# A change to a kernel

A Trainium2 kernel in Tile for eight cores. Each change is traced through the code before it is run; then its result is given, and at the end why.

## The inputs

From the reference program:

~~~python
D_MODEL = 1024
BATCH = 1
SEQ = 512
DEPTH = 2
MLA_HEADS = 8
MLA_NOPE = 64
MLA_ROPE = 32
MLA_V = 64
MLA_QK = MLA_NOPE + MLA_ROPE
MLA_Q_RANK = 256
MLA_KV_RANK = 128
ROPE_THETA = 10000.0
Q_BLOCK = 128
MOBA_HEADS = 8
MOBA_HEAD_DIM = 64
MOBA_W = MOBA_HEADS * MOBA_HEAD_DIM
MOBA_BLOCK = 256
MOBA_TOPK = 3
MOBA_Q_CHUNK = 16
S5_GROUP = 16
S5_GROUPS = D_MODEL // S5_GROUP
S5_STATE = 64
S5_CHUNK = 128
DT_MIN = 1e-3
DT_MAX = 1e-1
D_FF = 4 * D_MODEL
EPS = 1e-6
N_EVEN = (DEPTH + 1) // 2
N_ODD = DEPTH // 2
IN_SIZES = [MLA_Q_RANK, MLA_KV_RANK, MLA_ROPE, MOBA_W, MOBA_W, MOBA_W]
IN_COLS = sum(IN_SIZES)
IN_SPLITS = [int(v) for v in np.cumsum(IN_SIZES)[:-1]]
MIX_WIDTH = MLA_HEADS * MLA_V + MOBA_W
kernel_name = "hybrid_mla_moba_s5_block"
~~~

The reference program's inputs, by name, type and shape, before any split over the cores:

~~~text
x: bfloat16 [1, 512, 1024]
mix_norm_g: bfloat16 [2, 1024]
ffn_norm_g: bfloat16 [2, 1024]
w_in: bfloat16 [1, 1024, 1952]
g_cq: bfloat16 [1, 256]
w_uq: bfloat16 [1, 256, 768]
g_ckv: bfloat16 [1, 128]
w_ukv: bfloat16 [1, 128, 1024]
g_qn_mla: bfloat16 [1, 96]
g_kn_mla: bfloat16 [1, 96]
g_qn_moba: bfloat16 [1, 64]
g_kn_moba: bfloat16 [1, 64]
w_o: bfloat16 [1, 1024, 1024]
lam_re: bfloat16 [1, 64, 64]
lam_im: bfloat16 [1, 64, 64]
log_dt: bfloat16 [1, 64]
b_re: bfloat16 [1, 64, 64, 16]
b_im: bfloat16 [1, 64, 64, 16]
c_re: bfloat16 [1, 64, 16, 64]
c_im: bfloat16 [1, 64, 16, 64]
d_skip: bfloat16 [1, 1024]
w_glu: bfloat16 [1, 1024, 2048]
w_ff1: bfloat16 [2, 1024, 4096]
w_ff2: bfloat16 [2, 4096, 1024]
~~~

## The kernel

This version passes the check below. Parts that the changes do not touch are left out, as marked.

~~~python
import numpy as np
import ml_dtypes
from concourse import mybir
import concourse.bass as bass
AF = mybir.ActivationFunctionType
ALU = mybir.AluOpType
AX = mybir.AxisListType
ET = mybir.EngineType
F32 = mybir.dt.float32
BF = mybir.dt.bfloat16
FH = mybir.dt.float16
ALL = ("core_a", "core_b", "hbm")
EPS = 1e-6
LN_EXP = "natural_log_exp_and_others"
GELU_TANH = "gelu_apprx_tanh_and_others"
def input_shard_spec():
    return {
        "w_uq": (None, None, ALL),
        "w_ukv": (None, None, ALL),
        "w_o": (None, None, ALL),
        "lam_re": (None, ALL, None),
        "lam_im": (None, ALL, None),
        "log_dt": (None, ALL),
        "b_re": (None, ALL, None, None),
        "b_im": (None, ALL, None, None),
# ... lines 26 to 32 stand in the diff
C_KS, C_K8, C_M4, C_ID, C_END = 0, 17, 81, 85, 213
def _constants():
    cf = np.zeros((128, C_END), np.float32)
    inv = (np.float32(10000.0) ** (-np.arange(16, dtype=np.float32) / np.float32(16))).astype(np.float32)
    ang = inv[:, None] * np.arange(512, dtype=np.float32)[None, :]
    c, s = np.cos(ang), np.sin(ang)
    ct = np.concatenate([c, c, -s, s]).astype(np.float32)
    p = np.arange(128)
    cf[:, C_KS:C_K8] = np.concatenate([np.arange(9), np.arange(8)[::-1]])[None, :]
    cf[:, C_K8:C_M4] = 8 * np.arange(64)[None, :]
    cf[:, C_M4:C_ID] = (p[:, None] // 32) == np.arange(4)[None, :]
    cf[:, C_ID:C_END] = np.eye(128)
    cb = np.zeros((128, 640), np.float32)
    cb[:, 0:128] = np.eye(128)
    cb[:, 128:256] = np.where(p[None, :] > p[:, None], -1e30, 0.0)
    cb[:, 256:384] = (p[:, None] % 32) == (p[None, :] % 32)
# ... lines 49 to 65 stand in the diff
            tc.psum_pool(name="ps", bufs=3) as pp:
# ... lines 67 to 73 stand in the diff
            buf("og", [128, 8, 256]), buf("xg0", [128, 8, 256]), buf("rv0", [128, 8, 256]),
            buf("gg", [128, 8, 256]), buf("xg1", [128, 8, 256]), buf("rv1", [128, 8, 256]),
            buf("fo", [128, 8, 2, 128]))
        st0, st1 = buf("st0", [8, 256], F32), buf("st1", [8, 256], F32)
        st2 = buf("st2", [128, 8, 2], F32)
        cg = qp.tile([128, 8, 2, 64], FH, name="cg", bufs=1)
        vg_ = qp.tile([128, 8, 64], FH, name="ckvg", bufs=1)
# ... lines 81 to 85 left out
        def send(dst, src, pat=None, a2a=False):
            sem = cc.sems[sem_i[0]]
            sem_i[0] += 1
            if a2a:
                inc = cc.remote_dma_broadcast_einops(dst, src, remote_sem=sem, rearrange=pat)
            else:
                inc = cc.remote_dma_broadcast_einops(dst, src, remote_sem=sem, repeat=pat)
# ... lines 93 to 99 stand in the diff
        V.memset(junk[:], 0.0)
        cb = wp.tile([128, 640], BF, name="cb")
        cf = wp.tile([128, C_END], F32, name="cf")
        gm = wp.tile([8, 128], BF, name="gm")
        gl = wp.tile([8, 128], BF, name="gl")
# ... lines 105 to 111 stand in the diff
        wuq = wp.tile([128, 2, 96], BF, name="wuq")
        wukv = wp.tile([128, 128], BF, name="wukv")
        Bd = [wp.tile([128, 4, 16], BF, name=f"Bd{i}") for i in range(2)]
        Cn = [wp.tile([128, 2, 64], BF, name=f"Cn{i}") for i in range(2)]
        mg = ins["mix_norm_g"]
# ... lines 117 to 132 stand in the diff
        for j in range(3):
            A.dma_start(out=wh[:, :, 64 * j:64 * j + 64],
                        in_=wi[:, bass.ds(apid * 64 + (416 + 512 * j), 64)].rearrange("(b p) c -> p b c", p=128))
        vpid = V.partition_id()
        G.dma_start(out=gt2[9:10, 0:64], in_=ins["g_qn_moba"][:, :])
        G.dma_start(out=gt2[10:11, 0:64], in_=ins["g_kn_moba"][:, :])
        G.dma_start(out=gt2[4:6, :], in_=ins["g_cq"][0].rearrange("(b p) -> b p", p=128))
        G.dma_start(out=gt2[6:7, :], in_=ins["g_ckv"][:, :])
# ... lines 141 to 154 stand in the diff
        BA = wp.tile([128, 2, 4, 8, 32], BF, name="BA")
        CA = wp.tile([128, 2, 4, 12, 32], BF, name="CA")
        V.memset(eps[:], EPS)
        V.memset(eps2[:], EPS * EPS)
        V.memset(onesf[:], 1.0)
        V.memset(epsf[:], EPS)
# ... lines 161 to 169 left out
        def gc(i):
            return gcol2[:, i:i + 1]
        def rsqrt_act(dst, src, scale=1.0, power=-0.5, bias=None):
            A.activation(dst, src, AF.Ln, bias=eps[0:dst.shape[0], :] if bias is None else bias, scale=scale)
            return A.activation(dst, dst, AF.Exp, scale=power)
        def dummies(n):
            scr = ps([128, 512], name="scr", tag="c")
            for _ in range(n):
                T.matmul(scr[:], lhsT=junk[:, 0:128], rhs=junk[:], start=True, stop=True)
# ... lines 179 to 182 left out
        xg = qp.tile([128, 8, 512], FH, name="xg", bufs=1)
        def x_tile(t):
            xps = ps([128, 8, 128], BF, "xps")
            for b in range(8):
                T.transpose(xps[:, b, :], xr[:, t, b * 128:(b + 1) * 128], identb)
            if t == 0:
                gm_t()
            V.tensor_tensor(xg[:, :, t * 128:(t + 1) * 128], xps[:], gcol[:, 0:8].unsqueeze(2).to_broadcast([128, 8, 128]),
# ... lines 191 to 197 stand in the diff
            V.tensor_scalar(dg[:, t], identb, ms4[:, t:t + 1], None, ALU.mult)
        pid = S.partition_id()
        S.dma_start(out=cso[:], in_=ct_d[:, bass.ds(pid * 64, 64)].rearrange("(k p) f -> p k f", p=32))
        S.dma_start(out=wuq[:], in_=ins["w_uq"][0].rearrange("(b p) c -> p b c", p=128))
        S.dma_start(out=wukv[:], in_=ins["w_ukv"][0])
        S.dma_start(out=CS[64:128, :], in_=ct_d[:, :])
        for i, bn in enumerate(("b_re", "b_im")):
# ... lines 205 to 211 stand in the diff
            for d in range(2):
                S.dma_start(out=Cn[i][:, d, :], in_=ins[cn_][0].rearrange("g o p -> (g o) p"))
        SCs = wp.tile([128, 2, 4, 17], F32, name="SCs")
        SC = wp.tile([128, 2, 4, 64], F32, name="SC")
        rtab = wp.tile([128, 2, 4, 32], F32, name="rtab")
        r8 = wp.tile([128, 4], F32, name="r8")
# ... lines 218 to 232 stand in the diff
        lr, li = gcol[:, 8:12], gcol[:, 12:16]
# ... lines 234 to 285 stand in the diff
            G.tensor_tensor(ak[:, 1], E[:], SCs[:, 0], ALU.mult)
            w = qp.tile([128, 2, 4], F32, name="w", bufs=1)
            nr = qp.tile([128, 4], F32, name="nr", bufs=1)
            G.tensor_scalar(nr[:], ak[:, 0, :, 1], -1.0, None, ALU.add)
            G.tensor_tensor(w[:, 0], nr[:], lr, ALU.mult)
            G.tensor_tensor(t4[:, 0], ak[:, 1, :, 1], li, ALU.mult)
            G.tensor_tensor(w[:, 0], w[:, 0], t4[:, 0], ALU.add)
# ... lines 293 to 303 left out
            G.tensor_tensor(wk[:, 1], wk[:, 1], t8[:, 1], ALU.add)
        def cprod(dst, a_, b_, k, o, G=G):
            sh = [128, 4, k, 16]
            av = [v.unsqueeze(2).to_broadcast(sh) for v in a_]
            bv = [v.unsqueeze(3).to_broadcast(sh) for v in b_]
            t1 = wp.tile([128, 4, 9, 16], F32, name="ct1", tag="ct1", bufs=1)
# ... lines 310 to 322 stand in the diff
                cp = ps([128, 128], BF, "cp", "b")
                T.transpose(cp[:], Cn[i][:].rearrange("p d f -> p (d f)"), identb)
                for g in range(2):
                    p = slice(64 * g, 64 * g + 64)
# ... lines 327 to 339 stand in the diff
                                        BA[:, ri, 2 * q2 + qq, 4 * sh:4 * sh + 4, :].rearrange("p s f -> p (s f)"), identb)
                    A.activation(TT[:, ri, 2 * q2:2 * q2 + 2], tps[:], AF.Copy)
        def tab_DE():
            dm = tp.tile([128, 4], BF, name="dm", bufs=1)
            V.tensor_scalar(dm[:], cf[:, C_M4:C_ID], gc(3), None, ALU.mult)
            dcp = ps([128, 4], name="dcp", tag="b")
# ... lines 346 to 359 left out
        Vt = ap.tile([128, 4, 128], BF, name="Vt")
        cT = qp.tile([128, 3, 64], FH, name="cT", bufs=1)
        kT = qp.tile([32, 64], FH, name="kT", bufs=1)
        rs4 = wp.tile([128, 4], F32, name="rs4")
        wo = wp.tile([128, 8, 128], BF, name="wo")
        w1, w2 = [], []
        for l in range(2):
            w1.append(wp.tile([128, 8, 512], BF, name=f"w1_{l}"))
            w2.append(wp.tile([128, 4, 1024], BF, name=f"w2_{l}"))
        wg = wp.tile([128, 8, 2, 128], BF, name="wg")
        def gate(t, src):
            V.tensor_copy(t, src)
# ... lines 372 to 387 left out
        def moba_qk(hh):
            p = ps([128, 256], name="qkp")
            for b in range(8):
                T.matmul(p[:], lhsT=wh[:, b, 0:128], rhs=xg[:, b, hh * 256:(hh + 1) * 256], start=b == 0, stop=b == 7)
            hBs[hh] = p
# ... lines 393 to 399 left out
        def moba_sq(hh):
            sq = qp.tile([128, 256], BF, name="sqm")
            A.activation(sq[:], hBs[hh][:], AF.Square, scale=0.125)
            return sq
        def moba_ss(hh, sq):
            p = ps([128, 256], name="ssm", tag="c")
            T.matmul(p[:], lhsT=onesb[:, 0:128], rhs=sq[:], start=True, stop=False)
            for t in range(2):
                T.matmul(p[:, t * 128:(t + 1) * 128], lhsT=epsf[:], rhs=dg[:, 2 * hh + t], start=False, stop=t == 1)
            rs = qp.tile([128, 256], F32, name="rsm")
            rsqrt_act(rs[:], p[:], bias=eps2[:])
            return rs
        def moba_n(hh, rs):
            cols = slice(hh * 256, (hh + 1) * 256)
            V.scalar_tensor_tensor(QT[0:64, 1, cols], hBs[hh][0:64], gq[0:64, 1:2], rs[0:64], ALU.mult, ALU.mult)
# ... lines 415 to 421 stand in the diff
                for b in range(8):
                    T.matmul(pc[0:m, j], lhsT=wsh[:, b, o:o + m], rhs=xo[:, b], start=b == 0, stop=b == 7)
            sq = qp.tile([128, 3, 64], BF, name="sqc", bufs=1)
            A.activation(sq[:], pc[:, 0:3], AF.Square)
            kr = qp.tile([32, 2, 64], F32, name="kr", bufs=1)
            V.tensor_tensor(kr[:], pc[0:32, 3:5], cso[:], ALU.mult)
            V.tensor_tensor(kr[:, 0], kr[:, 0], kr[:, 1], ALU.add)
            sp = ps([128, 3, 64], name="spc", tag="b")
# ... lines 430 to 433 left out
            rs = qp.tile([128, 3, 64], F32, name="rsc", bufs=1)
# ... lines 435 to 443 left out
        qks = {}
# ... lines 445 to 452 left out
        def mla_a(hh):
# ... lines 454 to 458 left out
            T.matmul(p[:, 1], lhsT=dup[:], rhs=kg[:, R4, :], start=False, stop=True)
            pv = ps([128, 2, 64], name="pv", tag="b")
            for t in range(2):
                T.matmul(pv[:, t], lhsT=vg_[:].rearrange("p r f -> p (r f)")[:, hh * 256 + t * 128:hh * 256 + (t + 1) * 128],
                         rhs=wukvg[:, 128:192], start=True, stop=True)
# ... lines 464 to 470 stand in the diff
            sp = ps([128, 2, 256], name="ssl", tag="c")
            for i in range(2):
# ... lines 473 to 478 stand in the diff
        on = ap.tile([128, 4, 128], BF, name="on")
        Ps, PTs, rinvs = {}, {}, {}
        def scores(h, i):
            n, k = (i + 1) * 128, (64 if h else 128)
            sp = ps([128, 512], name="sp")
            if i:
                T.matmul(sp[:, 0:i * 128], lhsT=QT[0:k, h, i * 128:n], rhs=KT[0:k, h, 0:i * 128], start=True, stop=True)
            T.matmul(sp[:, i * 128:n], lhsT=QT[0:k, h, i * 128:n], rhs=KT[0:k, h, i * 128:n], start=True, stop=False)
            T.matmul(sp[:, i * 128:n], lhsT=identb, rhs=cb[:, 128:256], start=False, stop=True)
            nm = ap.tile([128, 1], F32, name=f"nm{h}{i}")
            V.tensor_reduce(nm[:], sp[:, 0:n], AX.X, ALU.max, negate=True)
            P = ap.tile([128, 512], BF, name="P", tag="P", bufs=3)
            rsum = ap.tile([128, 1], F32, name=f"rsum{h}{i}")
            A.activation(P[:, 0:n], sp[:, 0:n], AF.Exp, bias=nm[:], accum_out=rsum[:])
            rinv = ap.tile([128, 1], F32, name=f"rinv{h}{i}")
            Ps[h, i], rinvs[h, i] = P, (rinv, rsum)
        def probs_t(h, i, act):
            n = (i + 1) * 128
            P = Ps[h, i]
            ptp = ps([128, 512], BF, "ptp", "c")
            for j in range(i + 1):
                T.transpose(ptp[:, j * 128:(j + 1) * 128], P[:, j * 128:(j + 1) * 128], identb)
            PT = ap.tile([128, 512], BF, name="PT", tag="PT", bufs=3)
            V.reciprocal(rinvs[h, i][0][:], rinvs[h, i][1][:])
            if act:
                A.activation(PT[:, 0:n], ptp[:, 0:n], AF.Copy)
            else:
                V.tensor_copy(PT[:, 0:n], ptp[:, 0:n])
            PTs[h, i] = PT
        def values(h, i):
            po = ps([128, 64], name="po", tag="b")
            for j in range(i + 1):
                T.matmul(po[:], lhsT=PTs[h, i][:, j * 128:(j + 1) * 128], rhs=Vt[:, j, 64 * h:64 * h + 64],
                         start=j == 0, stop=j == i)
            V.tensor_scalar(on[:, i, 64 * h:64 * h + 64], po[:], rinvs[h, i][0][:], None, ALU.mult)
        def attn_out(hh):
            op = ps([128, 256], BF, "op", "b")
            for t in range(2):
                T.transpose(op[:, t * 128:(t + 1) * 128], on[:, 2 * hh + t, :], identb)
            ob = ap.tile([128, 256], BF, name=f"ob{hh}")
            A.activation(ob[:], op[:], AF.Copy)
            send(og[hh][:], ob[:], "R p f -> S p R f")
        xo = qp.tile([128, 8, 64], FH, name="xo", bufs=1)
        dgo = qp.tile([128, 64], F32, name="dgo", bufs=1)
# ... lines 523 to 606 stand in the diff
        def stats_sq(xT_, hh):
            sq = tp.tile([128, 256], BF, name="sq")
            A.activation(sq[:], xT_[:, H(hh)], AF.Square)
            return sq
        def stats_send(sq, dst):
            sp = ps([1, 256], name="ssp", tag="b")
            T.matmul(sp[:], lhsT=ones1[:], rhs=sq[:], start=True, stop=True)
            sr = tp.tile([1, 256], F32, name="sr")
            V.tensor_copy(sr[:], sp[:])
            send(dst[:], sr[:], "R p f -> S (R p) f")
        def stats_row(src):
# ... lines 618 to 634 stand in the diff
            V.tensor_tensor(uT[:, 2 * m2:2 * m2 + 2, :], rl[:], rl[:], ALU.mult)
        def wo_step(hh):
            yp = ps([128, 256], name="yp", tag="b")
            for t in range(2):
                T.matmul(yp[:, t * 128:(t + 1) * 128], lhsT=xc[:, 2 * hh + t, :], rhs=identb, start=t == 0, stop=False)
            for r in range(8):
                T.matmul(yp[:], lhsT=wo[:, r, :], rhs=og[hh][:, r, :], start=False, stop=r == 7)
            pay = tp.tile([128, 256], BF, name="pay0")
            V.tensor_scalar(pay[:], yp[:], gc(1), None, ALU.mult)
            send(xg0[hh][:], pay[:], "R p f -> S p R f")
# ... lines 645 to 697 stand in the diff
                    for sh in range(2):
                        T.matmul(vp[:, ri, q, :], lhsT=TT[:, ri, q, sh, :], rhs=U[:, q, sh, :],
                                 start=sh == 0, stop=sh == 1)
            return U, vp
        def s5b(hh, vp):
            sin = SC[:, 0, :, hh * 32:32 + hh * 32].unsqueeze(1).to_broadcast([128, 2, 4, 32])
# ... lines 704 to 728 left out
        def s5y(hh, U):
# ... lines 730 to 740 left out
            gp = ps([128, 2, 4, 32], name="s5g", tag="b")
# ... lines 742 to 746 left out
        def gg_send(hh, gp):
            gt = tp.tile([128, 256], BF, name="gt")
            V.tensor_copy(gt[:], gp[:].rearrange("p a b c -> p (a b c)"))
            send(gg[hh][:], gt[:], "R p f -> S p R f")
        def glu_mm(hh):
            vg = ps([128, 2, 256], name="glu")
            for t in (1, 0):
                for r in range(8):
                    T.matmul(vg[:, t, :], lhsT=wg[:, r, t, :], rhs=gg[hh][:, r, :], start=r == 0, stop=r == 7)
            th = tp.tile([128, 256], F32, name="th", bufs=1)
            A.activation(th[:], vg[:, 1, :], AF.Tanh, scale=0.5)
            return vg, th
# ... lines 759 to 770 stand in the diff
            sp = ps([128, 2], name="ssp2", tag="b")
            for j in range(2):
                T.matmul(sp[:, j:j + 1], lhsT=sq[:, j * 128:(j + 1) * 128], rhs=ones1[:], start=True, stop=True)
# ... lines 774 to 780 stand in the diff
                         rhs=w2[1][:, m, dh * 512:(dh + 1) * 512], start=m == 0, stop=m == 3)
# ... lines 782 to 860 stand in the diff
        s5c(1, sc, U)
        gp = s5y(1, U)
        gg_send(1, gp)
        glu_stats(0)
        u0, p0 = new_u(), new_part()
        for m2 in range(2):
            ff1(1, xg1[0], u0, m2)
        vg, th = glu_mm(1)
        glu_out(1, vg, th)
# ... lines 870 to 888 stand in the diff
~~~

## The check

Each version is built for the chip and then run in the instruction-level simulator with its race detector on. The run must end, and the outputs must be finite and agree with the reference within bounds. A version can fail by a data race, a semaphore race, a deadlock, NaN or inf, wrong values, a read of memory that it has not written, or a refusal by the build. The simulator fills memory that was never written with NaN and refuses most reads of bytes that still belong to an earlier tile. Tile gives a tile its slot at its first write; tiles of one tag take their slots in the order in which the code first writes them, while other ready work may be reordered; a deadlock over slots is found when the kernel is built.

## Change 1, to the kernel above

~~~diff
--- before.py
+++ after.py
@@ -26,7 +26,6 @@
         "c_re": (None, ALL, None, None),
         "c_im": (None, ALL, None, None),
         "d_skip": (None, ALL),
-        "ffn_norm_g": (None, ALL),
         "w_ff1": (None, None, ALL),
         "w_ff2": (None, ALL, None),
     }
@@ -49,17 +48,18 @@
     cb[0:96, 384:512] = 1.0
     cb[0:32, 576:608] = np.eye(32)
     cb[0:32, 608:640] = np.eye(32)
-    return cf, cb.astype(ml_dtypes.bfloat16), ct
+    return cf, cb.astype(ml_dtypes.bfloat16), ct, np.eye(128).astype(ml_dtypes.bfloat16)
 def kernel(tc, ins, outs):
     nc = tc.nc
     MAN = {ET.PE, ET.Activation, ET.DVE, ET.Pool}
     V, A, G, T, S = nc.vector, nc.scalar, nc.gpsimd, nc.tensor, nc.sync
     out = outs[0][0]
     x = ins["x"][0]
-    cf_np, cb_np, ct_np = _constants()
+    cf_np, cb_np, ct_np, id_np = _constants()
     cf_d = nc.inline_tensor(cf_np, name="constf")
     cb_d = nc.inline_tensor(cb_np, name="constb")
     ct_d = nc.inline_tensor(ct_np, name="constt")
+    id_d = nc.inline_tensor(id_np, name="consti")
     def preload(name):
         tc.keep_in_program_order(A.preload_act_table_set(name))
     with tc.sbuf_pool(name="wts", bufs=1) as wp, tc.sbuf_pool(name="act", bufs=1) as ap, \
@@ -67,7 +67,7 @@
         qpool = tc.sbuf_pool(name="early", bufs=2)
         qp = qpool.__enter__()
         def ps(shape, dt=F32, name="ps", tag="a"):
-            return pp.tile(shape, dt, tag=tag, name=name, bufs=2 if tag == "c" else 3)
+            return pp.tile(shape, dt, tag=tag, name=name, bufs=4 if tag == "a" else 2)
         def buf(name, shape, dt=BF):
             return [ap.tile(shape, dt, name=f"{name}{h}") for h in range(2)]
         og, xg0, rv0, gg, xg1, rv1, fo = (
@@ -93,7 +93,6 @@
             cc.wait_inc(sem, inc, acquire=[dst])
         man = tc.manual_schedule(engines=MAN)
         man.__enter__()
-        preload(LN_EXP)
         xr = qp.tile([128, 4, 1024], BF, name="xr", bufs=1)
         xc = wp.tile([128, 4, 128], BF, name="xc")
         junk = wp.tile([128, 512], BF, name="junk")
@@ -105,7 +104,7 @@
         ldt = wp.tile([4, 2], BF, name="ldt")
         gt2 = wp.tile([32, 128], BF, name="gt2")
         gt3 = wp.tile([32, 128], BF, name="gt3")
-        CS = wp.tile([128, 512], F32, name="CS")
+        CS = qp.tile([128, 512], F32, name="CS", bufs=1)
         cso = wp.tile([32, 2, 64], F32, name="cso")
         wsh = qp.tile([128, 8, 448], BF, name="wsh", bufs=1)
         wh = qp.tile([128, 8, 192], BF, name="wh", bufs=1)
@@ -117,16 +116,23 @@
         wi = ins["w_in"][0]
         wi_sh = wi[:, 0:416].rearrange("(b p) c -> p b c", p=128)
         xt = x.rearrange("(t p) c -> p t c", p=128)
-        for t in range(4):
+        idn = wp.tile([128, 128], BF, name="idn")
+        identb = idn[:]
+        preload(LN_EXP)
+        S.dma_start(out=xr[:, 0], in_=xt[:, 0])
+        S.dma_start(out=idn[:], in_=id_d[:, :])
+        A.dma_start(out=gm[:], in_=mg[0].rearrange("(b p) -> b p", p=128))
+        S.dma_start(out=xr[:, 1], in_=xt[:, 1])
+        A.dma_start(out=ldt[:], in_=ins["log_dt"][0].rearrange("(q g) -> q g", g=2))
+        S.dma_start(out=gl[0:4, :], in_=ins["lam_re"][0].rearrange("(q g) p -> q (g p)", g=2))
+        S.dma_start(out=gl[4:8, :], in_=ins["lam_im"][0].rearrange("(q g) p -> q (g p)", g=2))
+        for t in range(2, 4):
             S.dma_start(out=xr[:, t], in_=xt[:, t])
-        A.dma_start(out=gm[:], in_=mg[0].rearrange("(b p) -> b p", p=128))
-        A.dma_start(out=cb[:], in_=cb_d[:, :])
-        A.dma_start(out=cf[:, 0:C_ID], in_=cf_d[:, 0:C_ID])
-        G.dma_start(out=ldt[:], in_=ins["log_dt"][0].rearrange("(q g) -> q g", g=2))
-        G.dma_start(out=gl[0:4, :], in_=ins["lam_re"][0].rearrange("(q g) p -> q (g p)", g=2))
-        G.dma_start(out=gl[4:8, :], in_=ins["lam_im"][0].rearrange("(q g) p -> q (g p)", g=2))
+        G.dma_start(out=cf[:, 0:C_ID], in_=cf_d[:, 0:C_ID])
+        G.dma_start(out=cb[:], in_=cb_d[:, :])
         V.memset(gt2[:], 0.0)
         V.memset(gt3[:], 0.0)
+        V.memset(CS[0:64, :], 1.0)
         for g in range(2):
             S.dma_start(out=wsh[:, 4 * g:4 * g + 4, 0:416], in_=wi_sh[:, 4 * g:4 * g + 4, :])
         apid = A.partition_id()
@@ -141,14 +147,13 @@
         for r, nm in ((7, "g_qn_mla"), (8, "g_kn_mla")):
             G.dma_start(out=gt2[r:r + 1, 0:96], in_=ins[nm][:, :])
             G.dma_start(out=gt2[r:r + 1, 96:128], in_=ins[nm][:, 64:96])
-        identb = cb[:, 0:128]
         identf = cf[:, C_ID:C_END]
         idh = wp.tile([128, 128], FH, name="idh")
         id4 = wp.tile([4, 4], F32, name="id4")
         eps = wp.tile([128, 1], F32, name="eps")
         eps2 = wp.tile([128, 1], F32, name="eps2")
-        onesf = wp.tile([128, 128], F32, name="onesf")
-        epsf = wp.tile([128, 128], F32, name="epsf")
+        onesf = qp.tile([128, 128], F32, name="onesf", bufs=1)
+        epsf = qp.tile([128, 128], F32, name="epsf", bufs=1)
         onesb = wp.tile([128, 384], BF, name="onesb")
         ones1 = wp.tile([128, 1], BF, name="ones1")
         ones8 = wp.tile([8, 128], F32, name="ones8")
@@ -191,7 +196,7 @@
                             ALU.mult)
         ms4 = wp.tile([128, 4], F32, name="ms4")
         dg = qp.tile([128, 4, 128], F32, name="dg", bufs=1)
-        jx = ap.tile([128, 1024], BF, name="jx", tag="P2", bufs=1)
+        jx = qp.tile([128, 1024], BF, name="jx", bufs=1)
         def x_ms(t):
             A.activation(jx[:], xr[:, t], AF.Square, scale=1.0 / 32, accum_out=ms4[:, t:t + 1])
         def x_dg(t):
@@ -205,7 +210,8 @@
             S.dma_start(out=Bd[i][:], in_=ins[bn][0].rearrange("(q g) p i -> (g p) q i", g=2))
         S.dma_start(out=cf[:, C_ID:C_END], in_=cf_d[:, C_ID:C_END])
         S.dma_start(out=gt3[0:1, :], in_=mg[1:2, bass.ds(pid * 128, 128)])
-        S.dma_start(out=gt3[1:3, :], in_=ins["ffn_norm_g"][:, :])
+        S.dma_start(out=gt3[1:2, :], in_=ins["ffn_norm_g"][0:1, bass.ds(pid * 128, 128)])
+        S.dma_start(out=gt3[8:16, :], in_=ins["ffn_norm_g"][1].rearrange("(b p) -> b p", p=128))
         S.dma_start(out=gt3[3:4, :], in_=ins["d_skip"][:, :])
         S.dma_start(out=xc[:], in_=x[:, bass.ds(pid * 128, 128)].rearrange("(t p) c -> p t c", p=128))
         for i, cn_ in enumerate(("c_re", "c_im")):
@@ -218,15 +224,12 @@
         E = wp.tile([128, 4, 17], F32, name="E")
         I2P, MAGIC = float(np.float32(1.0 / (2 * np.pi))), 12582912.0
         def angles(E_, pool, n, k, nm):
-            ph = pool.tile([128, 4, n], F32, name="ph" + nm, bufs=1)
             u = pool.tile([128, 2, 4, n], F32, name="u" + nm, bufs=1)
             m = pool.tile([128, 2, 4, n], F32, name="m" + nm, bufs=1)
-            E_.tensor_tensor(ph[:], aw[:, 1].unsqueeze(2).to_broadcast([128, 4, n]),
+            E_.tensor_tensor(u[:, 0], aw2[:].unsqueeze(2).to_broadcast([128, 4, n]),
                              k.unsqueeze(1).to_broadcast([128, 4, n]), ALU.mult)
-            E_.tensor_scalar(u[:, 0], ph[:], I2P, None, ALU.mult)
-            E_.tensor_scalar(u[:, 1], ph[:], I2P, 0.25, ALU.mult, ALU.add)
-            E_.tensor_scalar(m[:], u[:], MAGIC, None, ALU.add)
-            E_.tensor_scalar(m[:], m[:], MAGIC, None, ALU.subtract)
+            E_.tensor_scalar(u[:, 1], u[:, 0], 0.25, None, ALU.add)
+            E_.tensor_scalar(m[:], u[:], MAGIC, MAGIC, ALU.add, ALU.subtract)
             E_.tensor_tensor(u[:], u[:], m[:], ALU.subtract)
             return u
         dtx = qp.tile([4, 2, 64], F32, name="dtx", bufs=1)
@@ -234,52 +237,48 @@
         den = qp.tile([128, 4], F32, name="den", bufs=1)
         t4 = qp.tile([128, 2, 4], F32, name="t4", bufs=1)
         aw = wp.tile([128, 2, 4], F32, name="aw")
-        dummies(6)
+        aw2 = wp.tile([128, 4], F32, name="aw2")
+        dummies(4)
         x_tile(0)
+        V.tensor_copy(id4[:], identb[0:4, 0:4])
+        V.tensor_copy(idh[:], identb)
         x_ms(0)
+        A.activation(dtx[:], ldt[:].unsqueeze(2).to_broadcast([4, 2, 64]), AF.Exp)
         dummies(1)
         x_tile(1)
         x_ms(1)
-        dummies(1)
-        x_tile(2)
-        x_ms(2)
-        dummies(1)
-        x_tile(3)
-        A.activation(dtx[:], ldt[:].unsqueeze(2).to_broadcast([4, 2, 64]), AF.Exp)
-        x_ms(3)
-        V.tensor_copy(id4[:], identb[0:4, 0:4])
         glp = ps([128, 8], BF, "glp", "b")
         T.transpose(glp[:], gl[:], identb[0:8, 0:8])
         dps = ps([128, 4], name="dps", tag="b")
         T.matmul(dps[:], lhsT=dtx[:].rearrange("q g p -> q (g p)"), rhs=id4[:], start=True, stop=True)
-        for t in range(3):
-            x_dg(t)
+        x_tile(2)
+        x_ms(2)
         V.tensor_copy(gcol[:, 8:16], glp[:])
         V.tensor_tensor(aw[:, 0], lr, dps[:], ALU.mult)
         V.tensor_tensor(aw[:, 1], li, dps[:], ALU.mult)
-        x_dg(3)
+        V.tensor_scalar(aw2[:], aw[:, 1], I2P, None, ALU.mult)
         G.tensor_tensor(E[:], aw[:, 0].unsqueeze(2).to_broadcast([128, 4, 17]),
                         cf[:, C_KS:C_K8].unsqueeze(1).to_broadcast([128, 4, 17]), ALU.mult)
         us = angles(G, qp, 17, cf[:, C_KS:C_K8], "s")
         for g in range(2):
             G.tensor_copy(wsh[:, :, 416 + 16 * g:432 + 16 * g], wsh[:, :, 400 - 16 * g:416 - 16 * g])
+        dummies(1)
+        x_tile(3)
+        x_ms(3)
         A.activation(E[:], E[:], AF.Exp)
         A.activation(r8[:], aw[:, 0], AF.Exp, scale=8.0)
         preload("trig_and_small")
         A.activation(SCs[:], us[:], AF.Sin, scale=6.283185)
         preload(LN_EXP)
-        G.memset(BA[:], 0.0)
-        G.memset(CA[:], 0.0)
+        G.tensor_tensor(den[:], lr, lr, ALU.mult)
+        G.tensor_tensor(t4[:, 0], li, li, ALU.mult)
+        G.tensor_tensor(den[:], den[:], t4[:, 0], ALU.add)
         TT = wp.tile([128, 2, 4, 2, 128], BF, name="TT")
         DE = wp.tile([128, 4, 256], BF, name="DE")
         ak = wp.tile([128, 2, 4, 17], F32, name="ak")
         wk = wp.tile([128, 2, 4, 8], F32, name="wk")
         Cd = wp.tile([128, 3, 4, 16], F32, name="Cd")
         def tab_small():
-            G.tensor_tensor(den[:], lr, lr, ALU.mult)
-            G.tensor_tensor(t4[:, 0], li, li, ALU.mult)
-            G.tensor_tensor(den[:], den[:], t4[:, 0], ALU.add)
-            V.reciprocal(den[:], den[:])
             G.tensor_copy(rtab[:], r8[:].unsqueeze(1).unsqueeze(3).to_broadcast([128, 2, 4, 32]))
             G.memset(rtab[:, :, :, 0:1], 0.0)
             G.tensor_tensor(ak[:, 0], E[:], SCs[:, 1], ALU.mult)
@@ -310,13 +309,13 @@
             t2 = wp.tile([128, 4, 9, 16], F32, name="ct2", tag="ct2", bufs=1)
             t1, t2 = [t[:].rearrange("p q k f -> p (q k f)")[:, 0:64 * k]
                       .rearrange("p (q k f) -> p q k f", k=k, f=16) for t in (t1, t2)]
-            G.tensor_tensor(t1, av[0], bv[0], ALU.mult)
-            G.tensor_tensor(t2, av[1], bv[1], ALU.mult)
+            ops = [lambda: G.tensor_tensor(t1, av[0], bv[0], ALU.mult), lambda: G.tensor_tensor(t2, av[1], bv[1], ALU.mult)]
             for g in range(2):
                 p = slice(64 * g, 64 * g + 64)
-                G.tensor_tensor(dst(g), t1[p], t2[p], o)
+                ops.append(lambda g=g, p=p: G.tensor_tensor(dst(g), t1[p], t2[p], o))
+            return ops
         def tab_B(ri):
-            cprod(lambda g: BA[64 * g:64 * g + 64, ri, :, :, 16 * g:16 * g + 16],
+            return cprod(lambda g: BA[64 * g:64 * g + 64, ri, :, :, 16 * g:16 * g + 16],
                   [Bd[ri][:], Bd[1 - ri][:]], [wk[:, 0], wk[:, 1]], 8, ALU.add if ri else ALU.subtract)
         def tab_Cd():
             for i in range(2):
@@ -327,13 +326,16 @@
                     V.tensor_copy(Cd[p, i], cp[p, :].rearrange("p (q g o) -> p q g o", g=2, o=16)[:, :, g, :])
             V.tensor_scalar(Cd[:, 2], Cd[:, 1], -1.0, None, ALU.mult)
         def tab_C(ri, eng):
-            cprod(lambda g: CA[64 * g:64 * g + 64, ri, :, 3:12, 16 * g:16 * g + 16],
+            return cprod(lambda g: CA[64 * g:64 * g + 64, ri, :, 3:12, 16 * g:16 * g + 16],
                   [Cd[:, 2 if ri else 0], Cd[:, 0 if ri else 1]], [ak[:, 0, :, 0:9], ak[:, 1, :, 0:9]], 9, ALU.subtract,
                   eng)
-        def tab_TT():
-            for ri in range(2):
+        def run(ops):
+            for o in ops:
+                o()
+        def tab_TT(ri):
+            if True:
                 for q2 in range(2):
-                    tps = ps([128, 2, 2, 128], BF, "tps", "b")
+                    tps = ps([128, 2, 2, 128], BF, "tps", "c")
                     for qq in range(2):
                         for sh in range(2):
                             T.transpose(tps[:, qq, sh, :],
@@ -415,7 +417,7 @@
             V.tensor_tensor(KT[0:64, 1, cols], hBs[hh][64:128], rs[64:128], ALU.mult)
         def moba_vt(hh, p):
             for t in range(2):
-                A.activation(Vt[:, 2 * hh + t, 64:128], p[:, t], AF.Copy, scale=rs4[:, 2 * hh + t:2 * hh + t + 1])
+                V.tensor_scalar(Vt[:, 2 * hh + t, 64:128], p[:, t], rs4[:, 2 * hh + t:2 * hh + t + 1], None, ALU.mult)
         def own_a():
             pc = ps([128, 5, 64], name="pc")
             for j, o, m in ((0, 0, 128), (1, 128, 128), (2, 256, 128), (3, 384, 32), (4, 416, 32)):
@@ -464,7 +466,7 @@
             sq = qp.tile([128, 2, 256], BF, name="sql")
             A.activation(sq[:], p[:], AF.Square, scale=float(96 ** -0.5))
             V.tensor_tensor(QT[:, 0, hh * 256:(hh + 1) * 256], p[:, 0], CS[:, hh * 256:(hh + 1) * 256], ALU.mult)
-            A.activation(Vt[:, 2 * hh:2 * hh + 2, 0:64], pv[:], AF.Copy)
+            V.tensor_copy(Vt[:, 2 * hh:2 * hh + 2, 0:64], pv[:])
             qks[hh] = p, sq
         def mla_b(hh):
             p, sq = qks[hh]
@@ -473,6 +475,9 @@
                 T.matmul(sp[:, i], lhsT=cb[:, 384:512], rhs=sq[:, i], start=True, stop=True)
             rs = qp.tile([128, 2, 256], F32, name="rsl")
             rsqrt_act(rs[:], sp[:])
+            qks[hh] = p, rs
+        def mla_c(hh):
+            p, rs = qks[hh]
             q = QT[:, 0, hh * 256:(hh + 1) * 256]
             V.tensor_tensor(q, q, rs[:, 0], ALU.mult)
             V.tensor_tensor(KT[:, 0, hh * 256:(hh + 1) * 256], p[:, 1], rs[:, 1], ALU.mult)
@@ -523,84 +528,92 @@
         gq = wp.tile([128, 2], F32, name="gq")
         wuqg = wp.tile([128, 2, 128], FH, name="wuqg")
         wukvg = wp.tile([128, 192], FH, name="wukvg")
+        dup = wp.tile([32, 128], FH, name="dup")
         V.memset(wukvg[:, 64:128], 0.0)
-        dup = wp.tile([32, 128], FH, name="dup")
         V.tensor_copy(xo[:], xg[:, :, bass.ds(vpid * 64, 64)])
+        for t in range(4):
+            x_dg(t)
         V.tensor_copy(dgo[:], dg[:].rearrange("p t f -> p (t f)")[:, bass.ds(vpid * 64, 64)])
-        V.memset(CS[0:64, :], 1.0)
         V.tensor_copy(dup[:], cb[0:32, 512:640])
-        dummies(4)
+        dummies(5)
         own_a()
         load_wo()
         load_ffn(0, cT[0:1, 2, 0:1])
+        u8 = angles(G, wp, 64, cf[:, C_K8:C_M4], "8")
+        rsqrt_act(rs4[:], ms4[:])
         moba_qk(0)
         vp0 = moba_v(0)
-        gps2 = ps([128, 32], BF, "gps2", "b")
+        sq0 = moba_sq(0)
+        moba_qk(1)
+        gps2 = ps([128, 32], BF, "gps2", "c")
         T.transpose(gps2[:], gt2[:], identb[0:32, 0:32])
         V.tensor_copy(gcol2[:, 4:16], gps2[:, 4:16])
         V.scalar_tensor_tensor(gq[:, 0:1], gc(7), float(96 ** -0.5), gc(8), ALU.mult, ALU.mult)
         V.scalar_tensor_tensor(gq[:, 1:2], gc(9), float(64 ** -0.5), gc(10), ALU.mult, ALU.mult)
-        sq = moba_sq(0)
-        rsm0 = moba_ss(0, sq)
-        moba_qk(1)
+        rsm0 = moba_ss(0, sq0)
         mla_w()
+        sq1 = moba_sq(1)
         vp1 = moba_v(1)
-        rsqrt_act(rs4[:], ms4[:])
         moba_n(0, rsm0)
-        sq = moba_sq(1)
         moba_vt(0, vp0)
-        rsm1 = moba_ss(1, sq)
+        rsm1 = moba_ss(1, sq1)
         scores(1, 0)
+        V.reciprocal(den[:], den[:])
+        tab_small()
+        G.memset(BA[:], 0.0)
+        G.memset(CA[:], 0.0)
+        run(tab_B(0))
         mla_a(0)
-        scores(1, 1)
         moba_n(1, rsm1)
         moba_vt(1, vp1)
+        scores(1, 1)
         mla_b(0)
+        mla_a(1)
         probs_t(1, 0, False)
-        tab_small()
-        u8 = angles(G, wp, 64, cf[:, C_K8:C_M4], "8")
-        mla_a(1)
+        mla_b(1)
         probs_t(1, 1, False)
+        mla_c(0)
+        values(1, 0)
         scores(0, 0)
-        mla_b(1)
-        values(1, 0)
+        values(1, 1)
         scores(0, 1)
-        values(1, 1)
+        dummies(1)
         probs_t(0, 0, False)
+        scores(1, 2)
+        mla_c(1)
+        probs_t(0, 1, False)
+        values(0, 0)
         qpool.__exit__(None, None, None)
         tpool = tc.sbuf_pool(name="late", bufs=2)
         tp = tpool.__enter__()
-        dummies(1)
-        scores(1, 2)
-        probs_t(0, 1, True)
-        values(0, 0)
+        scores(0, 2)
         values(0, 1)
         attn_out(0)
-        tab_B(0)
+        run(tab_B(1))
+        probs_t(1, 2, False)
+        scores(1, 3)
         dummies(1)
-        scores(0, 2)
-        probs_t(1, 2, False)
-        dummies(1)
-        scores(1, 3)
+        probs_t(0, 2, True)
         values(1, 2)
-        probs_t(0, 2, False)
+        scores(0, 3)
+        values(0, 2)
+        tab_TT(0)
+        gf = wp.tile([128, 8], F32, name="gf")
         gps3 = ps([128, 32], BF, "gps3", "b")
         T.transpose(gps3[:], gt3[:], identb[0:32, 0:32])
         V.tensor_copy(gcol2[:, 0:4], gps3[:, 0:4])
+        V.tensor_copy(gf[:], gps3[:, 8:16])
         dummies(1)
-        scores(0, 3)
-        values(0, 2)
         probs_t(1, 3, True)
-        dummies(1)
+        probs_t(0, 3, False)
         values(1, 3)
-        probs_t(0, 3, True)
         values(0, 3)
         attn_out(1)
         x1 = tp.tile([128, 512], F32, name="x1", bufs=1)
         x2 = tp.tile([128, 512], F32, name="x2", bufs=1)
         x3 = tp.tile([128, 512], F32, name="x3", bufs=1)
         Hs = tp.tile([128, 2, 4, 65], BF, name="Hs", bufs=1)
-        G.memset(Hs[:, :, :, 0:1], 0.0)
+        V.memset(Hs[:, :, :, 0:1], 0.0)
         Gst = [tp.tile([128, 2, 4, 32], F32, name=f"Gst{h}", bufs=1) for h in range(2)]
         def H(hh):
             return slice(hh * 256, (hh + 1) * 256)
@@ -618,17 +631,18 @@
             bp = ps([128, 256], name="bp", tag="b")
             T.matmul(bp[:], lhsT=ones8[:], rhs=src[:], start=True, stop=True)
             return bp
-        def fold(rv):
-            sp = ps([128, 256], name="fsum", tag="b")
+        def fold(rv, res):
+            sp = ps([128, 256], name="fsum")
+            res(sp)
             for r in range(8):
-                T.matmul(sp[:], lhsT=identb, rhs=rv[:, r, :], start=r == 0, stop=r == 7)
+                T.matmul(sp[:], lhsT=identb, rhs=rv[:, r, :], start=False, stop=r == 7)
             return sp
         def ff1(l, xg, uT, m2):
             up = ps([128, 2, 256], name="up")
             for mm in range(2):
                 m = 2 * m2 + mm
                 for r in range(8):
-                    T.matmul(up[:, mm, :], lhsT=w1[l][:, r, m * 128:(m + 1) * 128], rhs=xg[:, r, :],
+                    T.matmul(up[:, mm, :], lhsT=(w1g if l else w1[0])[:, r, m * 128:(m + 1) * 128], rhs=xg[:, r, :],
                              start=r == 0, stop=r == 7)
             rl = tp.tile([128, 2, 256], BF, name="rl")
             A.activation(rl[:], up[:], AF.Relu)
@@ -645,53 +659,56 @@
             sq = tp.tile([128, 256], BF, name="sq")
             A.activation(sq[:], yp[:], AF.Square)
             A.activation(x1[:, H(hh)], yp[:], AF.Copy)
-            stats_send(sq, st0[hh])
+            return sq
         rinv0 = [None, None]
         def ms_row0(hh):
             bp = stats_row(st0[hh])
             row = tp.tile([128, 256], F32, name="row0")
-            V.tensor_scalar(row[:], bp[:], 1.0 / 1024, EPS, ALU.mult, ALU.add)
-            V.reciprocal(row[:], row[:])
+            rsqrt_act(row[:], bp[:], scale=1.0 / 1024, power=-1.0)
             rinv0[hh] = row
-        def ff2a(uT, part, b2):
+        def ff2a(hh, uT, part, b2):
             pp_ = ps([128, 2, 256], name="f2p", tag="c")
             for bb in range(2):
                 b = 2 * b2 + bb
                 for m in range(4):
                     T.matmul(pp_[:, bb, :], lhsT=w2[0][:, m, b * 128:(b + 1) * 128], rhs=uT[:, m, :],
                              start=m == 0, stop=m == 3)
-            if b2 % 2:
-                V.tensor_copy(part[:, 2 * b2:2 * b2 + 2, :], pp_[:])
-            else:
-                A.activation(part[:, 2 * b2:2 * b2 + 2, :], pp_[:], AF.Copy)
+            V.tensor_tensor(part[:, 2 * b2:2 * b2 + 2, :], pp_[:], rinv0[hh][:].unsqueeze(1).to_broadcast([128, 2, 256]),
+                            ALU.mult)
         def new_u():
             return tp.tile([128, 4, 256], BF, name="uT", tag="uT")
         def new_part():
             return tp.tile([128, 8, 256], BF, name="part", tag="part")
         def reduce0(hh):
-            sp = fold(rv0[hh])
-            d = tp.tile([128, 256], F32, name="d0")
-            V.tensor_tensor(d[:], sp[:], rinv0[hh][:], ALU.mult)
-            V.tensor_tensor(x2[:, H(hh)], d[:], x1[:, H(hh)], ALU.add)
-            return stats_sq(x2, hh)
+            sp = fold(rv0[hh], lambda p: T.matmul(p[:], lhsT=identf, rhs=x1[:, H(hh)], start=True, stop=False))
+            sq = tp.tile([128, 256], BF, name="sq")
+            A.activation(sq[:], sp[:], AF.Square)
+            hs = tp.tile([128, 8, 32], BF, name="hs")
+            V.tensor_scalar(hs[:].rearrange("p s c -> p c s"), sp[:].rearrange("p (c s) -> p c s", s=8), gc(0), None, ALU.mult)
+            A.activation(x2[:, H(hh)], sp[:], AF.Copy)
+            return sq, hs
         def s5_norm(hh):
-            bp = stats_row(st1[hh])
-            row = tp.tile([128, 256], F32, name="row")
+            bp = ps([128, 2, 32], name="bp1", tag="b")
+            for s4 in range(4):
+                T.matmul(bp[32 * s4:32 * s4 + 32], lhsT=ones8[:, 0:32],
+                         rhs=st1[hh][:].rearrange("r (c h f) -> r f h c", h=2, f=4)[:, s4], start=True, stop=True,
+                         tile_position=(0, 32 * s4))
+            row = tp.tile([128, 2, 32], F32, name="row")
             rsqrt_act(row[:], bp[:], scale=1.0 / 1024)
             preload(GELU_TANH)
             return row
-        def s5a(hh, row):
-            hs = tp.tile([128, 8, 32], BF, name="hs")
-            V.scalar_tensor_tensor(hs[:].rearrange("p s c -> p c s"), x2[:, H(hh)].rearrange("p (c s) -> p c s", s=8),
-                                   gc(0), row[:].rearrange("p (c s) -> p c s", s=8), ALU.mult, ALU.mult)
+        def s5u(hs):
             up = ps([128, 4, 64], name="s5u", tag="b")
             for q in range(4):
                 for s4 in range(4):
                     T.matmul(up[32 * s4:32 * s4 + 32, q, :], lhsT=identb[:, 32 * q:32 * q + 32],
                              rhs=hs[:].rearrange("p (h f) c -> p f h c", f=4)[:, s4], start=True, stop=True,
                              tile_position=(0, 32 * s4))
+            return up
+        def s5a(hh, up, row):
             U = tp.tile([128, 4, 2, 32], BF, name="U")
-            V.tensor_copy(U[:].rearrange("p q h c -> p q (h c)"), up[:])
+            V.tensor_tensor(U[:], up[:].rearrange("p q (h c) -> p q h c", h=2), row[:].unsqueeze(1).to_broadcast([128, 4, 2, 32]),
+                            ALU.mult)
             vp = ps([128, 2, 4, 32], name="s5v", tag="c")
             for ri in range(2):
                 for q in range(4):
@@ -759,12 +776,11 @@
         def glu_out(hh, vg, th):
             z = tp.tile([128, 256], F32, name="z", bufs=1)
             V.scalar_tensor_tensor(z[:], th[:], 1.0, vg[:, 0, :], ALU.add, ALU.mult)
-            V.scalar_tensor_tensor(x3[:, H(hh)].rearrange("p (c s) -> p c s", s=8),
-                                   z[:].rearrange("p (s c) -> p c s", s=8), 0.5,
-                                   x2[:, H(hh)].rearrange("p (c s) -> p c s", s=8), ALU.mult, ALU.add)
             pay = tp.tile([128, 256], BF, name="pay1")
-            V.tensor_scalar(pay[:], x3[:, H(hh)], gc(2), None, ALU.mult)
+            zr, xr_ = z[:].rearrange("p (s c) -> p c s", s=8), x2[:, H(hh)].rearrange("p (c s) -> p c s", s=8)
+            V.scalar_tensor_tensor(pay[:].rearrange("p (c s) -> p c s", s=8), zr, 0.5, xr_, ALU.mult, ALU.add)
             send(xg1[hh][:], pay[:], "R p f -> S p R f")
+            V.scalar_tensor_tensor(x3[:, H(hh)].rearrange("p (c s) -> p c s", s=8), zr, 0.5, xr_, ALU.mult, ALU.add)
         def glu_stats(hh):
             sq = tp.tile([128, 256], BF, name="sq2")
             A.activation(sq[:], x3[:, H(hh)], AF.Square)
@@ -774,7 +790,7 @@
             sr = tp.tile([128, 2], F32, name="sr2")
             V.tensor_copy(sr[:], sp[:])
             send(st2[hh][:], sr[:], "R p f -> S p R f")
-        def ff2b(uT, part, j, dh):
+        def ff2b(uT, part, j, dh, rs):
             pp_ = ps([128, 512], name="f2q", tag="c")
             for m in range(4):
                 T.matmul(pp_[:], lhsT=uT[:, m, j * 128:(j + 1) * 128],
@@ -782,79 +798,81 @@
             dst = part[:].rearrange("p s (j c) -> p s j c", j=2)[:, 4 * dh:4 * dh + 4, j, :]
             src = pp_[:].rearrange("p (s c) -> p s c", s=4)
             if dh:
-                V.tensor_copy(dst, src)
+                V.tensor_scalar(dst, src, rs[:, j:j + 1], None, ALU.mult)
             else:
-                A.activation(dst, src, AF.Copy)
+                A.activation(dst, src, AF.Copy, scale=rs[:, j:j + 1])
         def res_prep(hh):
             rs = tp.tile([128, 2], F32, name="rs2")
             V.tensor_reduce(rs[:], st2[hh][:].rearrange("p r j -> p j r"), AX.X, ALU.add)
             V.tensor_scalar(rs[:], rs[:], 1.0 / 1024, EPS, ALU.mult, ALU.add)
             V.reciprocal(rs[:], rs[:])
-            xp = ps([128, 2, 128], name="xp", tag="b")
-            for j in range(2):
-                T.transpose(xp[:, j, :], x3[:, hh * 256 + j * 128:hh * 256 + (j + 1) * 128], identf)
-            xk = tp.tile([128, 2, 128], F32, name="xk")
-            A.activation(xk[:], xp[:], AF.Copy)
-            return rs, xk
-        def final(hh, rs, xk):
-            sp = fold(rv1[hh])
+            return rs
+        def final(hh):
+            def res(p):
+                for j in range(2):
+                    T.matmul(p[:, j * 128:(j + 1) * 128], lhsT=x3[:, hh * 256 + j * 128:hh * 256 + (j + 1) * 128], rhs=identf,
+                             start=j == 0, stop=False)
+            sp = fold(rv1[hh], res)
             fin = tp.tile([128, 2, 128], BF, name="fin")
-            for j in range(2):
-                V.scalar_tensor_tensor(fin[:, j, :], sp[:, j * 128:(j + 1) * 128], rs[:, j:j + 1], xk[:, j, :],
-                                       ALU.mult, ALU.add)
+            V.tensor_copy(fin[:], sp[:].rearrange("p (j c) -> p j c", j=2))
             send(fo[hh][:], fin[:], "R p j c -> S p R j c")
             ov = out[hh * 256:(hh + 1) * 256, :].rearrange("(j p) (r c) -> p j r c", p=128, c=128)
             for j in range(2):
                 (S if j else A).dma_start(out=ov[:, j], in_=fo[hh][:, :, j, :])
         cr = tp.tile([128, 2, 4], F32, name="cr", bufs=1)
+        w1g = tp.tile([128, 8, 512], FH, name="w1g", bufs=1)
         preload("trig_and_small")
         A.activation(SC[:], u8[:], AF.Sin, scale=6.283185)
         preload(LN_EXP)
-        wo_step(0)
+        c0, c1 = tab_C(0, G), tab_C(1, G)
+        sq0 = wo_step(0)
         tab_Cd()
-        wo_step(1)
-        tab_B(1)
-        tab_C(0, G)
+        c0[0]()
+        sq1 = wo_step(1)
+        u0, p0 = new_u(), new_part()
+        u1, p1 = new_u(), new_part()
+        ff1(0, xg0[0], u0, 0)
+        stats_send(sq0, st0[0])
+        stats_send(sq1, st0[1])
         load_ffn(1, x1[0:1, 0:1])
-        gate(wg[0:1, 0, 0, 0:1], x1[0:1, 0:1])
-        gate(wg[0:1, 0, 1, 0:1], x1[0:1, 0:1])
         for t in range(2):
+            gate(wg[0:1, 0, t, 0:1], x1[0:1, 0:1])
             S.dma_start(out=wg[:, :, t, :],
                         in_=ins["w_glu"][0][:, bass.ds(pid * 128 + 1024 * t, 128)].rearrange("(b p) c -> p b c", p=128))
-        u0, p0 = new_u(), new_part()
-        for m2 in range(2):
-            ff1(0, xg0[0], u0, m2)
+        run(c0[1:])
+        run(c1)
+        ff1(0, xg0[0], u0, 1)
         ms_row0(0)
-        tab_TT()
-        tab_C(1, V)
-        ff2a(u0, p0, 0)
-        ff2a(u0, p0, 1)
+        tab_TT(1)
         ms_row0(1)
-        ff2a(u0, p0, 2)
-        ff2a(u0, p0, 3)
+        ff1(0, xg0[1], u1, 0)
+        for b2 in range(4):
+            ff2a(0, u0, p0, b2)
         send(rv0[0][:], p0[:], "R p S f -> S p R f", a2a=True)
-        u1, p1 = new_u(), new_part()
-        for m2 in range(2):
-            ff1(0, xg0[1], u1, m2)
-        sq = reduce0(0)
-        ff2a(u1, p1, 0)
-        ff2a(u1, p1, 1)
+        ff1(0, xg0[1], u1, 1)
+        tab_DE()
+        for b in range(8):
+            V.tensor_scalar(w1g[:, b, :], w1[1][:, b, :], gf[:, b:b + 1], None, ALU.mult)
+        for b2 in range(2):
+            ff2a(1, u1, p1, b2)
+        sq, hs = reduce0(0)
+        ff2a(1, u1, p1, 2)
         stats_send(sq, st1[0])
-        ff2a(u1, p1, 2)
-        ff2a(u1, p1, 3)
+        up = s5u(hs)
+        ff2a(1, u1, p1, 3)
         send(rv0[1][:], p1[:], "R p S f -> S p R f", a2a=True)
         row = s5_norm(0)
-        U, vp = s5a(0, row)
-        tab_DE()
+        U, vp = s5a(0, up, row)
         sc = s5b(0, vp)
         s5c(0, sc, U)
-        sq = reduce0(1)
         gp = s5y(0, U)
         preload(LN_EXP)
+        gg_send(0, gp)
+        sq, hs = reduce0(1)
         stats_send(sq, st1[1])
-        gg_send(0, gp)
+        up = s5u(hs)
         row = s5_norm(1)
-        U, vp = s5a(1, row)
+        U, vp = s5a(1, up, row)
         sc = s5b(1, vp)
         vg, th = glu_mm(0)
         glu_out(0, vg, th)
@@ -870,19 +888,19 @@
         r0 = res_prep(0)
         for j in range(2):
             for dh in range(2):
-                ff2b(u0, p0, j, dh)
+                ff2b(u0, p0, j, dh, r0)
         send(rv1[0][:], p0[:], "R p S f -> S p R f", a2a=True)
         glu_stats(1)
         u1, p1 = new_u(), new_part()
         for m2 in range(2):
             ff1(1, xg1[1], u1, m2)
         r1 = res_prep(1)
-        final(0, *r0)
+        final(0)
         for j in range(2):
             for dh in range(2):
-                ff2b(u1, p1, j, dh)
+                ff2b(u1, p1, j, dh, r1)
         send(rv1[1][:], p1[:], "R p S f -> S p R f", a2a=True)
-        final(1, *r1)
+        final(1)
         man.__exit__(None, None, None)
         cctx.__exit__(None, None, None)
         tpool.__exit__(None, None, None)
~~~

### Trace

1. The hunks, in order.
- Shard spec drops `ffn_norm_g`; a new constant `consti`, loaded into `idn`, becomes `identb`.
- PSUM tags go from a/b/c = 3/3/2 to 4/2/2.
- Early DMAs are reordered; `CS`, `onesf`, `epsf`, `jx` move to the early pool; the `CS[0:64]` memset moves up.
- `gt3` row 1 and rows 8:16 now come from the full `ffn_norm_g`.
- `angles` uses `aw2` and a fused add/subtract of MAGIC.
- `den` work is hoisted; `cprod` returns lambdas; `tab_TT(ri)` uses tag c.
- `moba_vt` and the `Vt` copy move to V; `mla_b` splits into `mla_b`/`mla_c`; the attention order changes.
- `fold` starts from a residual matmul in tag a; `ff2a`/`ff2b` scale the partial sums.
- S5 normalisation moves behind the shuffle, with a tiled `bp1`; `w1g`, `gf` are new; `pay1` loses `gc(2)`.

2. PSUM total: 4+2+2 = 8 slots, and every printed tile fits 2 KiB: `xps` 8·128·2 = 2048, `glu` 2·256·4 = 2048. That fills the 8 banks exactly, as 3+3+2 did.

3. Does tag b, cut to two, jam? PE, ACT, DVE and Pool are in program order, so a jam needs a first write placed before the read that frees its slot. `glp` and `dps` fill two; V's copies of both follow before the next b. If `moba_v` (left out) uses b, `vp0` and `vp1` fill two while `gps2` now sits in c; `moba_vt(0)` frees one before `pv` of `mla_a(0)`, and `moba_vt(1)` another before `mla_a(1)`. In S5, `ssp`, `s5u`, then `bp1`: `ssp` is freed by `V.tensor_copy(sr[:], sp[:])`, so `up` plus `bp1` make two. `s5a` frees `up`, and `gg_send(0, gp)` now reads `gp` before `reduce0(1)` begins. What `s5y` takes in its unseen lines is not shown.

4. Tag a: `qk0`, `qk1`, `sp` and `mla_a(0)`'s `p` (its tag lies in unseen lines, taken as a) make at most four; `moba_n(0)` precedes `scores(1, 0)`, and `moba_n(1)` precedes `scores(1, 1)`. Later, two mla tiles stand until `mla_c`, leaving two slots for scores, each freed by its Exp. Tag c holds short tiles, and `s5v` only up to `s5b`. No cycle appears.

5. Order of attention. `scores(0, 0)` needs QT and KT head 0, written in `mla_c(0)`, which stands before it. `scores(0, 2)` follows `mla_c(1)`. `attn_out(0)` follows values (1,0), (1,1), (0,0), (0,1). Tag P, three slots: at `scores(1, 2)` the live ones are 01 and 12; at `scores(0, 3)` they are 13 and 03. PT: 12 and 02, then 13 and 03, all within three.

6. Are early-pool tiles used after `qpool.__exit__`? `CS` is read in `mla_a` and `mla_w`-time code, `epsf` in `moba_ss`, and `den` in `tab_small`, and `jx` is written in `x_ms`; all stand above the exit. The printed reader of `onesf` is missing, so that one stays unseen. `rsl`, handed from `mla_b` to `mla_c`, has two buffers for two halves, and `mla_c(1)` precedes the exit.

7. Lambdas: `c0, c1 = tab_C(0, G), tab_C(1, G)` makes two `ct1` tiles under `bufs=1` before any write. Would `c1` steal the slot? The slot goes at the first write; `c0[0]()` writes first, `run(c0[1:])` finishes, then `run(c1)`. `Cd` is filled by `tab_Cd()` before `c0[0]()`. Loop variables are bound by `g=g, p=p`. `run(tab_B(1))` precedes `tab_TT(1)`, and `run(tab_B(0))` precedes `tab_TT(0)`. BA and CA memsets precede both on Pool. `tab_DE` follows `c1`.

8. Phase: `aw2 = aw[:,1]*I2P`, times k, plus 0.25 for the cosine: the same quantity. The fused `MAGIC, MAGIC, ALU.add, ALU.subtract` needs a rounded fp32 intermediate; the Trainium skill gives the Vector ALU as fp32 but says nothing of rounding between GpSimd's two operations. With float32 per operation, the nearest integer still results. All operands are SBUF, legal for Pool.

9. FFN 0 algebra. relu(g x r)² = r²·relu(g x)², so scaling each core's partial by 1/(ms+eps) commutes with the sum. `rsqrt_act(row, bp, scale=1/1024, power=-1.0)` gives exp(−ln(ms+eps)). `ms_row0(0)` and `(1)` both precede their `ff2a`. In `fold`, the identf matmul has `start=True` over all 256 columns, and the eight others `start=False`, `stop=r == 7`; the sum gains x1. `ff2a` takes one PSUM input and one SBUF input.

10. FFN 1. `gt3[8:16]` transposed gives `gps3[p, 8+b]` = g[128b+p], matching block b of `xg1[:, r]`; `gf` scales `w1g`. Its FH against BF `xg1` is the mix already in `moba_qk`, with operands swapped. `gc(2)` has no printed user left. `r0` precedes `ff2b(u0…)`, and `rs[:, j:j+1]` is per token on partitions, as the output has tokens there.
`final`: x3 block as lhsT with identf gives the transpose. j=0 starts and clears the bank's bits; j=1 with `start=False` finds clear bits in columns 128:256 and overwrites, which is the Trainium skill's PSUM rule. The fold then adds on all 256.

11. S5 row. `st1` as `r (c h f) -> r f h c` gives token 8c+4h+f. `hs[:, s, c]` with s = 4h+f gives the same token in `up[32*s4…, q, h*32+c]`. For s4=0, h=1, c=2: token 20 on both sides; for s4=3, h=1, c=31: token 255. The last group lands on partitions 96:128. The four matmuls each start in their own quadrant of one bank with row position 0, so no `first_mm` clears another's bits; the skill lets different column tiles share a bank on disjoint partitions. `ones8[:, 0:32]` starts at partition 0, matching row 0; output start 32·s4 matches the column. K is 8 in fp32, which no printed tiled matmul used before; the skill states no bar. `eps[0:128]` serves the three-dimensional `row`. `U` reads one PSUM and one SBUF tensor.

12. Sends. Counts are unchanged; st0 sends now follow `ff1(0, xg0[0], u0, 0)`, which waits for `wo_step(0)`'s sends, earlier on every core. No circular wait. `sq0` and `sq1` use the two `sq` buffers. Slots of uT and part: u0, u1, then u0 again after its readers.

13. Tables. Ln/Exp in `ms_row0` run under `preload(LN_EXP)` after the Sin; `s5_norm` runs Ln/Exp before GELU; for the second half `preload(LN_EXP)` follows `s5y(0, U)`. Early Exp on `dtx` follows the moved preload.

14. Space: `w1g` adds 8 KiB late, but `CS`, `onesf`, `epsf`, `jx` (5 KiB) leave the permanent pools and `xk`, `d0`, most of `row` go; the total cannot be formed and growth is small.

15. Weighing: no fault followed to an end. The riskiest new access is the tiled fp32 `bp1` matmul, closed by `tile_position=(0, 32 * s4)` agreeing with its output slice; unseen tags in `s5y`, `mla_a` and `moba_v` leave a small deadlock risk. The forecast is a pass.

Verdict before the run: it passes the check (chance of passing: 75 in 100).

### Result

The version passed the check.

## Why change 1 passed

A near version read memory that it had not written, or went out of bounds:

~~~text
concourse.bass_interp.WorkerFailure: Worker process crashed during simulation: 1 (exit code 1), 2 (exit code 1), 3 (exit code 1), 4 (exit code 1), 5 (exit code 1), 6 (exit code 1), 7 (exit code 1), 8 (exit code 1)
Worker 1 raised RuntimeError: Attempt to read data for sbuf tensor CA_198 (id: 60) accessed memory that's partially uninitialized
(The other workers' errors are in this exception's `raised`, and on stderr.)
~~~

From that version to this one:

~~~diff
--- before.py
+++ after.py
@@ -562,4 +562,5 @@
         tab_small()
         G.memset(BA[:], 0.0)
+        G.memset(CA[:], 0.0)
         run(tab_B(0))
         mla_a(0)
~~~

One place that a single line can break is the zero fill of `CA`. The change drops `G.memset(CA[:], 0.0)` from the early Pool work and sets it again after `tab_small()`, beside the one for `BA`. `tab_C` does not cover the tile: it writes `CA[64 * g:64 * g + 64, ri, :, 3:12, 16 * g:16 * g + 16]`, which is 9 of 12 rows and 16 of 32 columns on each half. Per partition that is 2·4·9·16 = 1152 of 3072 elements; no printed line but the memset writes the other 1920.

The near version differs by that one line, and its run stopped with `CA_198` "partially uninitialized". The word "partially" fits a tile whose `tab_C` blocks were written and whose rest was not. The message does not name the reading instruction; it is likely in `tab_DE` or `s5y`, parts of which are left out.

In this version the memset stands before `c0[0]()` and both `tab_C` runs on Pool, which the code keeps in program order through `MAN`. In program order it therefore neither follows nor erases the blocks. The deciding rule, from the check's description and the message, is that most reads of memory the kernel has not written are refused.

On a chip. No chip run of this version is shown, and a pass in the simulator leaves that open.

The trace in hindsight. The forecast was right. Step 7 decided it for this risk with "BA and CA memsets precede both on Pool", but it did not say that `tab_C` leaves 1920 of 3072 elements to the memset, and step 1 does not list that memset's move.

Step 3 is false in "V's copies of both": `glp` is copied, while `dps` is read by two `V.tensor_tensor` multiplies; the slots are freed all the same. The other recounted numbers hold.

Step 14's "growth is small" is not what the printed tiles give. Late in the kernel `w1g` adds 8 KiB, while the 5 KiB that the step counts, two buffers each of `xk` and `d0` (4 KiB), 1.5 KiB of `row` and 1 KiB of the dropped `ph8` go, so the printed tiles shrink, provided that no left-out line uses the tag `P2` that `jx` had.

Steps 3, 4 and 6 rest partly on left-out lines: tags in `moba_v`, `mla_a` and `s5y`, readers of `onesf`, the read of `den` in `tab_small`, and "`mla_w`-time code" for `CS`. Step 8 guesses the rounding between the two fused operations. The result settles the slot doubts at the build, and the rest for the simulator only, the tiled fp32 matmul of step 11 included.

To carry over. When a change moves or drops a memset of a tile that is later filled by blocks, count what the blocks cover and check that the zero fill still precedes the first block in program order.
